# A change to a kernel

A Trainium2 kernel in Tile for eight cores. Each change is traced through the code before it is run; then its result is given, and at the end why.

## The inputs

From the reference program:

~~~python
D_MODEL = 2048
BATCH = 1
SEQ = 256
DEPTH = 2
N_MIXERS = 2
N_MOBA = (DEPTH + 1) // 2
N_RET = DEPTH // 2
MOBA_HEAD_DIM = 128
MOBA_HEADS = D_MODEL // MOBA_HEAD_DIM
MOBA_BLOCK = 256
MOBA_TOPK = 3
MOBA_Q_CHUNK = 32
ROPE_THETA = 10000.0
RET_HEADS = max(4, D_MODEL // 256)
RET_QK_DIM = D_MODEL // RET_HEADS
RET_V_DIM = 2 * D_MODEL // RET_HEADS
RET_CHUNK = 256
GN_EPS = 1e-5
FFN_DIM = 256 * ((8 * D_MODEL // 3 + 255) // 256)
CONV_WIDTH = 3
LN_EPS = 1e-5
DEEPNORM_ALPHA = (2 * DEPTH) ** 0.25
DEEPNORM_BETA = (8 * DEPTH) ** -0.25
PAD_MULT = math.lcm(MOBA_BLOCK, RET_CHUNK, MOBA_Q_CHUNK)
kernel_name = "moba_retnet_convffn_deepnorm_hybrid"
_drawn_inputs = setup_float32
def setup_float32(seed: int = 0) -> dict:
    key = jax.random.key(0)
    ks = jax.random.split(key, 14)
    D, F = D_MODEL, FFN_DIM
    nrm = lambda k, shape, scale: jax.random.normal(k, shape, jnp.float32) * scale
    return {
        "x": nrm(ks[0], (BATCH, SEQ, D), 1.0),
        "moba_wqkv": nrm(ks[1], (N_MOBA, D, 3 * D), D ** -0.5),
        "moba_wo": nrm(ks[2], (N_MOBA, D, D), D ** -0.5 * DEEPNORM_BETA),
        "ret_wq": nrm(ks[3], (N_RET, D, RET_HEADS * RET_QK_DIM), D ** -0.5),
        "ret_wk": nrm(ks[4], (N_RET, D, RET_HEADS * RET_QK_DIM), D ** -0.5),
        "ret_wv": nrm(ks[5], (N_RET, D, RET_HEADS * RET_V_DIM), D ** -0.5),
        "ret_wg": nrm(ks[6], (N_RET, D, RET_HEADS * RET_V_DIM), D ** -0.5),
        "ret_wo": nrm(ks[7], (N_RET, RET_HEADS * RET_V_DIM, D),
                      (RET_HEADS * RET_V_DIM) ** -0.5 * DEEPNORM_BETA),
        "ffn_w_in": nrm(ks[8], (DEPTH, D, 2 * F), D ** -0.5),
        "ffn_conv_w": nrm(ks[9], (DEPTH, CONV_WIDTH, 2 * F), CONV_WIDTH ** -0.5),
        "ffn_conv_b": nrm(ks[10], (DEPTH, 2 * F), 0.01),
        "ffn_w_out": nrm(ks[11], (DEPTH, F, D), F ** -0.5 * DEEPNORM_BETA),
        "ln_g": 1.0 + nrm(ks[12], (DEPTH, 2, D), 0.02),
        "ln_b": nrm(ks[13], (DEPTH, 2, D), 0.02),
    }
def setup_float32(seed=0):
    import zlib
    import numpy as np
    out = dict(_drawn_inputs(seed))
    spreads = {}
    factors = {'ffn_conv_b': 8.0}
    for name, (base, spread) in spreads.items():
        noise = np.random.default_rng([zlib.crc32(name.encode()), seed]).standard_normal(out[name].shape)
        drawn = base * np.exp(spread * noise) if base else spread * noise
        out[name] = __import__('jax').numpy.asarray(drawn.astype(out[name].dtype))
    for name, factor in factors.items():
        out[name] = (out[name] * factor).astype(out[name].dtype)
    return out
def setup_inputs():
    return {k: jnp.asarray(v).astype(jnp.bfloat16) for k, v in setup_float32(0).items()}
~~~

## The kernel

This version passes the check below.

~~~python
import ml_dtypes
import numpy as np
from concourse import mybir
import concourse.bass as bass
BF = mybir.dt.bfloat16
F32 = mybir.dt.float32
ACTF = mybir.ActivationFunctionType
ALU = mybir.AluOpType
AX = mybir.AxisListType
GROUPS = [list(range(8))]
D = 2048
FFN = 5632
FC = FFN // 8
ALPHA = 4.0 ** 0.25
NEG = -1.0e30
def input_shard_spec():
    s = ("core_a", "core_b", "hbm")
    return {
        "moba_wo": (None, s, None),
        "ret_wq": (None, None, s),
        "ret_wk": (None, None, s),
        "ret_wv": (None, None, s),
        "ret_wg": (None, None, s),
        "ret_wo": (None, s, None),
        "ffn_w_out": (None, s, None),
    }
def _tables():
    pos = np.arange(256, dtype=np.float32)
    invm = np.float32(10000.0) ** (-np.arange(0, 128, 2, dtype=np.float32) / np.float32(128))
    am = (pos[:, None] * invm[None, :]).astype(np.float32).T
    cm, sm = np.cos(am), np.sin(am)
    cos_m = np.concatenate([cm, cm], 0)
    sin_m = np.concatenate([-sm, sm], 0)
    invr = np.float32(10000.0) ** (-np.arange(0, 256, 2, dtype=np.float32) / np.float32(256))
    ar = (pos[:, None] * invr[None, :]).astype(np.float32).T
    rope = np.stack([cos_m, sin_m, np.cos(ar), np.sin(ar)], 1).astype(np.float32)
    i = np.arange(128)
    mask = np.where(i[None, :] <= i[:, None], 0.0, NEG).astype(np.float32)
    tok = (((i[:, None] % 32) // 8) == (np.arange(32)[None, :] // 8)).astype(np.float32) / 2048.0
    misc = np.concatenate([mask, tok], 1).astype(np.float32)
    ident = np.eye(128).astype(ml_dtypes.bfloat16)
    lg = np.log1p(-np.exp2(-5.0 - np.arange(8, dtype=np.float32))).astype(np.float32)
    n = np.arange(256, dtype=np.float32)
    m = np.arange(128, dtype=np.float32)
    diff = n[None, :] - m[:, None]
    dec = np.where(diff[None] >= 0, np.exp(np.maximum(diff, 0.0)[None] * lg[:, None, None]), 0.0)
    dec = (dec / 16.0).astype(np.float32).reshape(8 * 128, 256)
    return rope, misc, dec, ident
def kernel(tc, ins, outs):
    nc = tc.nc
    x = ins["x"]
    out = outs[0]
    rope_np, misc_np, dec_np, id_np = _tables()
    rope_d = nc.inline_tensor(rope_np)
    misc_d = nc.inline_tensor(misc_np)
    dec_d = nc.inline_tensor(dec_np)
    id_d = nc.inline_tensor(id_np)
    pid = nc.sync.partition_id()
    sync_dep = mybir.DependencyInfo(mybir.DependencyClass.Sync, mybir.DependencyReason.DATA)
    from contextlib import ExitStack
    es = ExitStack()
    with es:
        cst = es.enter_context(tc.sbuf_pool(name="cst", bufs=1))
        wp = es.enter_context(tc.sbuf_pool(name="wp", bufs=1))
        wk = es.enter_context(tc.sbuf_pool(name="wk", bufs=2))
        ex = es.enter_context(tc.sbuf_pool(name="ex", bufs=2))
        ps1 = es.enter_context(tc.psum_pool(name="ps1", bufs=3))
        ps3 = es.enter_context(tc.psum_pool(name="ps3", bufs=3))
        psm = es.enter_context(tc.psum_pool(name="psm", bufs=2))
        chain = []
        lim = [800 * 1024]
        def load(dst, src, small=False):
            i = nc.sync.dma_start(out=dst, in_=src)
            if small:
                return i
            size = 2
            for n in dst.shape:
                size *= n
            tot = size
            for prev, sz in reversed(chain):
                tot += sz
                if tot > lim[0]:
                    tc.add_manual_dep(i.ins, prev.ins.name, sync_dep, reason="dma throttle")
                    break
            chain.append((i, size))
            return i
        xn = [ex.tile([128, D], BF, name=f"xn{h}", tag="b4", bufs=6) for h in range(2)]
        misc = cst.tile([128, 160], F32, name="misc")
        ident = cst.tile([128, 128], BF, name="ident")
        rope = cst.tile([128, 4, 256], F32, name="rope")
        dec = cst.tile([128, 256], F32, name="dec")
        nc.scalar.dma_start(out=ident[:], in_=id_d[:])
        load(xn[0][:, 0:1024], x[0, 0:128, 0:1024])
        nc.scalar.dma_start(out=misc[:], in_=misc_d[:])
        load(xn[0][:, 1024:2048], x[0, 0:128, 1024:2048])
        def w4(name, tag="w4"):
            return wp.tile([128, 2048], BF, name=name, tag=tag, bufs=12 if tag == "w4" else 6)
        def load_rows(ap, name, rows, cols, dyn=None, tag="w4"):
            per = 2048 // cols
            tiles = []
            for k0 in range(0, rows // 128, per):
                t = w4(f"{name}{k0}", tag)
                tv = t[:].rearrange("p (k c) -> p k c", k=per)
                csl = slice(0, cols) if dyn is None else bass.ds(dyn, cols)
                if per > 1:
                    hp = per // 2 if dyn is not None else per // 4
                    for j in range(per // hp):
                        r0 = (k0 + j * hp) * 128
                        load(tv[:, j * hp:(j + 1) * hp, :], ap[r0:r0 + hp * 128, csl].rearrange("(k p) c -> p k c", p=128))
                else:
                    for j in range(4):
                        load(tv[:, 0, j * 512:(j + 1) * 512], ap[k0 * 128:(k0 + 1) * 128, j * 512:(j + 1) * 512])
                tiles.append(tv)
            def acc(k, c0, c1):
                return tiles[k // per][:, k % per, c0:c1]
            return acc
        wqkv = ins["moba_wqkv"][0]
        aq = load_rows(wqkv, "mq", D, 256, pid * 256)
        nc.scalar.dma_start(out=rope[:, 0:2, 0:128], in_=rope_d[:, 0:2, 0:128])
        load(xn[1][:, 0:1024], x[0, 128:256, 0:1024])
        load(xn[1][:, 1024:2048], x[0, 128:256, 1024:2048])
        ak = load_rows(wqkv, "mk", D, 256, pid * 256 + 2048)
        av = load_rows(wqkv, "mv", D, 256, pid * 256 + 4096)
        load(rope[:, 0:2, 128:256], rope_d[:, 0:2, 128:256], small=True)
        awo = load_rows(ins["moba_wo"][0], "mo", 256, 2048)
        hown = []
        for h in range(2):
            t = wk.tile([128, 256], BF, name=f"xo{h}", tag=f"lnhb{h}")
            load(t[:], x[0, bass.ds(pid * 16 + h * 128, 16), :].rearrange("t (c f) -> (t c) f", c=8), small=True)
            hown.append(t)
        lnt = {}
        def load_ln(i, j):
            for nm in ("g", "b"):
                t = cst.tile([128, 256], BF, name=f"ln{nm}{i}{j}", tag=f"ln{nm}", bufs=4)
                src = ins["ln_" + nm][i, j, :].rearrange("(c f) -> c f", c=8).unsqueeze(0).broadcast_to([16, 8, 256])
                load(t[:], src, small=True)
                lnt[(nm, i, j)] = t
        load_ln(0, 0)
        def load_conv(l):
            st = cst.tile([4, 2, FC], BF, name=f"cst{l}", tag="cstage")
            cw = ins["ffn_conv_w"][l].rearrange("q (g f) -> q g f", g=2)
            cb = ins["ffn_conv_b"][l].rearrange("(g f) -> g f", g=2)
            load(st[0:3, :, :], cw[:, :, bass.ds(pid * FC, FC)], small=True)
            load(st[3:4, :, :], cb[:, bass.ds(pid * FC, FC)].unsqueeze(0), small=True)
            return st
        cstage = [load_conv(0), None]
        SPL = [(0, 384), (384, 704)]
        def load_ffn(l):
            wi = ins["ffn_w_in"][l]
            tiles = {}
            for ci, (c0, c1) in enumerate(SPL):
                w = c1 - c0
                for kk in range(0, 16, 4):
                    for gi in range(2):
                        t = wp.tile([128, 4, w], BF, name=f"wi{l}_{ci}_{kk}_{gi}", tag=f"wi{ci}", bufs=8)
                        for q in range(0, 4, 2):
                            r0 = (kk + q) * 128
                            load(t[:, q:q + 2, :], wi[r0:r0 + 256, bass.ds(pid * FC + gi * FFN + c0, w)].rearrange("(k p) c -> p k c", p=128))
                        tiles[(ci, kk // 4, gi)] = t
            return tiles
        def load_wout(l):
            wo = ins["ffn_w_out"][l]
            ts = []
            for k in range(6):
                n = 128 if k < 5 else 64
                t = wp.tile([128, 2048], BF, name=f"wo{l}_{k}", tag="wo", bufs=6)
                for j in range(4):
                    load(t[0:n, j * 512:(j + 1) * 512], wo[k * 128:k * 128 + n, j * 512:(j + 1) * 512])
                ts.append(t)
            return ts
        wi0 = load_ffn(0)
        lim[0] = 900 * 1024
        wo0 = load_wout(0)
        load_ln(0, 1)
        load(rope[:, 2:4, :], rope_d[:, 2:4, :])
        load(dec[:], dec_d[bass.ds(pid * 128, 128), :], small=True)
        rq = load_rows(ins["ret_wq"][0], "rq", D, 256)
        rk = load_rows(ins["ret_wk"][0], "rk", D, 256)
        rv = load_rows(ins["ret_wv"][0], "rv", D, 512)
        rg = load_rows(ins["ret_wg"][0], "rg", D, 512)
        load_ln(1, 0)
        cstage[1] = load_conv(1)
        load_ln(1, 1)
        rwo = load_rows(ins["ret_wo"][0], "ro", 512, 2048, tag="wo")
        wi1 = load_ffn(1)
        wo1 = load_wout(1)
        mask = misc[:, 0:128]
        tokm = misc[:, 128:160]
        nhalf = cst.tile([128, 1], F32, name="nhalf")
        nc.gpsimd.memset(nhalf[:], -0.5)
        def conv_consts(l):
            p = psm.tile([128, 11, 4], BF, name="cps", tag="m")
            st = cstage[l]
            for gi in range(2):
                for i in range(5):
                    nc.tensor.transpose(p[:, gi * 5 + i, :], st[0:4, gi, i * 128:(i + 1) * 128], ident[0:4, 0:4])
                nc.tensor.transpose(p[gi * 64:gi * 64 + 64, 10, :], st[0:4, gi, 640:704], ident[0:4, 0:4])
            t = cst.tile([128, 11, 4], F32, name=f"cw{l}")
            nc.vector.tensor_copy(t[:], p[:])
            return t
        xT = [ex.tile([128, 16, 128], BF, name=f"xT{h}", tag="b4", bufs=6) for h in range(2)]
        def make_xT(h):
            for g in range(0, 16, 8):
                p = psm.tile([128, 8, 128], BF, name="xtp", tag="m")
                for k in range(8):
                    nc.tensor.transpose(p[:, k, :], xn[h][:, (g + k) * 128:(g + k + 1) * 128], ident[:])
                nc.vector.tensor_copy(xT[h][:, g:g + 4, :], p[:, 0:4, :])
                nc.scalar.copy(xT[h][:, g + 4:g + 8, :], p[:, 4:8, :])
        def reduce_scatter(part):
            m = ex.tile([128, 256], BF, name="rsm")
            with tc.collective(replica_groups=GROUPS, shared_outs=[m[:]], shared_ins=[part[:]], sems=1) as cc:
                (r,) = cc.sems
                n = cc.remote_dma_broadcast_einops(
                    m[:], part[:], remote_sem=r, reduce="R (S t) (c f) -> S (t c) f", op=ALU.add,
                    sizes={"S": 8, "t": 16, "c": 8, "f": 256})
                cc.wait_inc(r, n, acquire=[m[:]], acquire_for_writing=[part[:]])
            return m
        def all_gather(src, dst, pat, sizes=None):
            with tc.collective(replica_groups=GROUPS, shared_outs=[dst], sems=1) as cc:
                (r,) = cc.sems
                n = cc.remote_dma_broadcast_einops(dst, src, remote_sem=r, repeat=pat, sizes=sizes)
                cc.wait_inc(r, n, acquire=[dst])
        def exchange(i, j, h, mode, box):
            m = reduce_scatter(box["part", h])
            yield
            if mode == "out":
                dst = ex.tile([128, 2048], BF, name="fin", tag="b4", bufs=6)
                pat, sizes = "R (t c) f -> S (R t) (c f)", {"R": 8, "t": 16, "c": 8, "f": 256}
            else:
                dst = ex.tile([128, 8, 256], BF, name=f"hT{h}", tag="b4", bufs=6)
                pat, sizes = "R p f -> S p R f", None
            with tc.collective(replica_groups=GROUPS, shared_outs=[dst[:]], sems=1) as cc:
                (r,) = cc.sems
                s = wk.tile([128, 2], F32, name="lns")
                z = wk.tile([128, 2, 32], F32, name="lnz")
                y = wk.tile([128, 256], F32, name="lny")
                nc.vector.scalar_tensor_tensor(y[:], hown[h][:], ALPHA, m[:], op0=ALU.mult, op1=ALU.add, accum_out=s[:, 0:1])
                sq = wk.tile([128, 256], BF, name="lnsq")
                nc.scalar.activation(sq[:], y[:], ACTF.Square, accum_out=s[:, 1:2])
                nc.vector.tensor_scalar(z[:, 0, :], tokm, s[:, 0:1], None, op0=ALU.mult)
                nc.vector.tensor_scalar(z[:, 1, :], tokm, s[:, 1:2], 1e-5 / 32, op0=ALU.mult, op1=ALU.add)
                zt = wk.tile([128, 2, 32], F32, name="lnzt")
                nc.vector.transpose(zt[:].rearrange("p a b -> p (a b)"), z[:].rearrange("p a b -> p (a b)"))
                rr = wk.tile([128, 2], F32, name="lnrr")
                nc.vector.tensor_reduce(rr[:], zt[:], axis=AX.X, op=ALU.add)
                v = wk.tile([128, 1], F32, name="lnv")
                nc.vector.scalar_tensor_tensor(v[:], rr[:, 0:1], rr[:, 0:1], rr[:, 1:2], op0=ALU.mult, op1=ALU.subtract)
                nc.vector.tensor_scalar(v[:], v[:], -1.0, 1e-5, op0=ALU.mult, op1=ALU.max)
                rs = wk.tile([128, 1], F32, name="lnr")
                nc.gpsimd.tensor_tensor(rs[:], v[:], nhalf[:], op=ALU.pow)
                n1 = wk.tile([128, 256], F32, name="lnn")
                nc.vector.scalar_tensor_tensor(n1[:], y[:], rr[:, 0:1], lnt[("g", i, j)][:], op0=ALU.subtract, op1=ALU.mult)
                yield
                hb = wk.tile([128, 256], BF, name="lnhb", tag=f"lnhb{h}")
                nc.vector.scalar_tensor_tensor(hb[:], n1[:], rs[:], lnt[("b", i, j)][:], op0=ALU.mult, op1=ALU.add)
                hown[h] = hb
                if mode == "out":
                    src = hb
                else:
                    yield
                    p = psm.tile([128, 2, 16, 8], BF, name="lntp", tag="m")
                    for s2 in range(2):
                        nc.tensor.transpose(p[:, s2].rearrange("p t c -> p (t c)"), hb[:, s2 * 128:(s2 + 1) * 128], ident[:])
                    src = wk.tile([128, 256], BF, name="lnhs")
                    if mode == "k":
                        ov = src[:].rearrange("p (c s t) -> p s t c", c=8, s=2)
                    else:
                        ov = src[:].rearrange("p (t c s) -> p s t c", c=8, s=2)
                    nc.vector.tensor_copy(ov, p[:])
                n = cc.remote_dma_broadcast_einops(dst[:], src[:], remote_sem=r, repeat=pat, sizes=sizes)
                cc.wait_inc(r, n, acquire=[dst[:]])
            if mode == "out":
                nc.sync.dma_start(out=out[0, h * 128:(h + 1) * 128, :], in_=dst[:])
                return
            box["hT", h] = (hT_k if mode == "k" else hT_t)(dst)
            yield
        def hT_k(dst):
            v = dst[:].rearrange("p r (k t) -> p r k t", k=16)
            return lambda k: v[:, :, k, :]
        def hT_t(dst):
            v = dst[:].rearrange("p r (t k) -> p (r t) k", k=16)
            return lambda k: v[:, :, k]
        def out_proj(h, lhs, rhs, early, late, box):
            part = ex.tile([128, 2048], BF, name="part", tag="b4", bufs=6)
            ks = early + late
            ps = [ps3.tile([128, 512], F32, name="p3") for _ in range(2)]
            def mm(c, p, k):
                nc.tensor.matmul(p[:], lhs(k), rhs(k, c * 512, (c + 1) * 512), start=(k == ks[0]), stop=(k == ks[-1]))
            def evac(c, p):
                if c % 2 == 0:
                    nc.scalar.copy(part[:, c * 512:(c + 1) * 512], p[:])
                else:
                    nc.vector.tensor_copy(part[:, c * 512:(c + 1) * 512], p[:])
            for c in range(2):
                for k in early:
                    mm(c, ps[c], k)
            yield
            for k in late[:-1]:
                for c in range(2):
                    mm(c, ps[c], k)
            for c in range(2):
                mm(c, ps[c], ks[-1])
                evac(c, ps[c])
            for c in range(2, 4):
                p = ps3.tile([128, 512], F32, name="p3")
                for k in ks:
                    mm(c, p, k)
                evac(c, p)
                yield
            box["part", h] = part
        qkT, vt, att = {}, {}, {}
        def moba_qk(h, part, j0=0, j1=32):
            acc = (aq, ak)[part]
            if j0 == 0:
                att["pq", h, part] = ps1.tile([128, 2, 128], F32, name="pqk", tag="s1")
            pq = att["pq", h, part]
            for j in range(j0, j1):
                ti, k = divmod(j, 16)
                nc.tensor.matmul(pq[:, ti, :], acc(k, ti * 128, ti * 128 + 128), xT[h][:, k, :], start=(k == 0), stop=(k == 15))
            if j1 < 32:
                return
            tsl = slice(h * 128, h * 128 + 128)
            cosb = rope[:, 0, tsl].unsqueeze(1).broadcast_to([128, 2, 128])
            sinb = rope[:, 1, tsl].unsqueeze(1).broadcast_to([128, 2, 128])
            sw = wk.tile([128, 2, 128], F32, name="mosw", bufs=2)
            nc.scalar.copy(sw[0:64], pq[64:128])
            nc.scalar.copy(sw[64:128], pq[0:64])
            m1 = wk.tile([128, 2, 128], F32, name="mom1", bufs=2)
            nc.vector.tensor_tensor(m1[:], pq[:], cosb, op=ALU.mult)
            nc.vector.tensor_tensor(sw[:], sw[:], sinb, op=ALU.mult)
            qk = cst.tile([128, 2, 128], BF, name=f"moqk{h}{part}")
            nc.vector.tensor_tensor(qk[:], m1[:], sw[:], op=ALU.add)
            qkT[h, part] = qk
        def moba_v(h, k0, k1):
            if k0 == 0:
                att["pv", h] = ps1.tile([128, 256], F32, name="pv", tag="s1")
            pv = att["pv", h]
            for k in range(k0, k1):
                nc.tensor.matmul(pv[:], xT[h][:, k, :], av(k, 0, 256), start=(k == 0), stop=(k == 15))
            if k1 == 16:
                t = cst.tile([128, 256], BF, name=f"mov{h}")
                nc.scalar.copy(t[:], pv[:])
                vt[h] = t
        def moba_scores(h):
            nk = h + 1
            p = psm.tile([128, 2, 2, 128], F32, name="scps", tag="m")
            for hd in range(2):
                for kb in range(nk):
                    nc.tensor.matmul(p[:, hd, kb, :], qkT[h, 0][:, hd, :], qkT[kb, 1][:, hd, :], start=True, stop=True)
            sc = wk.tile([128, 2, 2, 128], F32, name="sc", bufs=2)
            mb = mask.unsqueeze(1).broadcast_to([128, 2, 128])
            if h == 1:
                nc.scalar.copy(sc[:, :, 0, :], p[:, :, 0, :])
            nc.vector.tensor_tensor(sc[:, :, h, :], p[:, :, h, :], mb, op=ALU.add)
            mx = wk.tile([128, 2], F32, name="mx")
            nc.vector.tensor_reduce(mx[:], sc[:, :, 0:nk, :], axis=AX.XY, op=ALU.max)
            sca = 128.0 ** -0.5
            nc.vector.tensor_scalar(mx[:], mx[:], -sca, None, op0=ALU.mult)
            pe = wk.tile([128, 2, 2, 128], BF, name="pexp", tag="t1k", bufs=6)
            rsum = wk.tile([128, 2], F32, name="rsum")
            for hd in range(2):
                nc.scalar.activation(pe[:, hd, 0:nk, :], sc[:, hd, 0:nk, :], ACTF.Exp, bias=mx[:, hd:hd + 1], scale=sca,
                                     accum_out=rsum[:, hd:hd + 1])
            nc.vector.reciprocal(rsum[:], rsum[:])
            for hd in range(2):
                nc.vector.tensor_scalar(pe[:, hd, 0:nk, :], pe[:, hd, 0:nk, :], rsum[:, hd:hd + 1], None, op0=ALU.mult)
            att["pe", h] = pe
        def moba_pt(h):
            nk = h + 1
            pt = psm.tile([128, 2, 2, 128], BF, name="ptp", tag="m")
            for hd in range(2):
                for kb in range(nk):
                    nc.tensor.transpose(pt[:, hd, kb, :], att["pe", h][:, hd, kb, :], ident[:])
            pts = wk.tile([128, 2, 2, 128], BF, name="pts", tag="t1k", bufs=6)
            nc.vector.tensor_copy(pts[:, :, 0:nk, :], pt[:, :, 0:nk, :])
            att["pts", h] = pts
        def moba_po(h):
            nk = h + 1
            po = psm.tile([128, 2, 128], F32, name="po", tag="m")
            for hd in range(2):
                for kb in range(nk):
                    nc.tensor.matmul(po[:, hd, :], vt[kb][:, hd * 128:(hd + 1) * 128], att["pts", h][:, hd, kb, :],
                                     start=(kb == 0), stop=(kb == nk - 1))
            oT = wk.tile([128, 2, 128], BF, name="oT")
            nc.scalar.copy(oT[:], po[:])
            att["oT", h] = oT
        def moba_out(h, box):
            oT = att["oT", h]
            for _ in out_proj(h, lambda k: oT[:, k, :], lambda k, a, b: awo(k, a, b), [0], [1], box):
                pass
        ubuf = {}
        def ffn(l, h, wi, wo, cw, box):
            hT = box["hT", h]
            if h == 0:
                ub = cst.tile([128, 11, 258], BF, name="ub", tag="ub")
                nc.gpsimd.memset(ub[:, :, 0:2], 0.0)
                ubuf[l] = ub
            ub = ubuf[l]
            t0 = 2 + h * 128
            hid = wk.tile([128, 6, 128], BF, name="hid")
            def lhs(gi, i, k):
                c0 = i * 128
                ci = 0 if c0 < 384 else 1
                c0 -= SPL[ci][0]
                n = min(128, SPL[ci][1] - SPL[ci][0] - c0)
                return wi[(ci, k // 4, gi)][:, k % 4, c0:c0 + n]
            slots = []
            for i in range(5):
                if i == 4:
                    slots.append((10, None))
                slots.append((i, 0))
                slots.append((5 + i, 1))
            c1s, c0s, gts = {}, {}, {}
            def stage1(n):
                ti, gi = slots[n]
                p = ps1.tile([128, 128], F32, name="pu", tag="s1")
                if ti < 10:
                    for k in range(16):
                        nc.tensor.matmul(p[:], lhs(gi, ti % 5, k), hT(k), start=(k == 0), stop=(k == 15))
                else:
                    for g2 in range(2):
                        for k in range(16):
                            nc.tensor.matmul(p[g2 * 64:g2 * 64 + 64, :], lhs(g2, 5, k), hT(k), start=(k == 0), stop=(k == 15))
                nc.scalar.copy(ub[:, ti, t0:t0 + 128], p[:])
                c2 = wk.tile([128, 128], F32, name="c2", bufs=3)
                nc.scalar.activation(c2[:], p[:], ACTF.Identity, bias=cw[:, ti, 3:4], scale=cw[:, ti, 2:3])
                c1 = wk.tile([128, 128], F32, name="c1", bufs=4)
                nc.vector.scalar_tensor_tensor(c1[:], ub[:, ti, t0 - 1:t0 + 127], cw[:, ti, 1:2], c2[:], op0=ALU.mult, op1=ALU.add)
                c1s[n] = c1
            def last(o, ti, c1, a, b):
                nc.vector.scalar_tensor_tensor(o, ub[a:b, ti, t0 - 2:t0 + 126], cw[a:b, ti, 0:1], c1[a:b, :], op0=ALU.mult, op1=ALU.add)
            def stage2(n):
                ti, gi = slots[n]
                if ti < 10:
                    c0 = wk.tile([128, 128], BF, name="c0", bufs=5)
                    last(c0[:], ti, c1s[n], 0, 128)
                    c0s[n] = c0
                else:
                    cg = wk.tile([64, 128], BF, name="cg", bufs=1)
                    cv = wk.tile([64, 128], BF, name="cv", bufs=1)
                    last(cg[:], 10, c1s[n], 0, 64)
                    last(cv[:], 10, c1s[n], 64, 128)
                    c0s[n] = (cg, cv)
            def gelu(n):
                ti, gi = slots[n]
                if ti < 5:
                    gt = wk.tile([128, 128], BF, name="gt", bufs=3)
                    nc.scalar.activation(gt[:], c0s[n][:], ACTF.Gelu_apprx_tanh)
                    gts[ti] = gt
                elif ti == 10:
                    gt = wk.tile([64, 128], BF, name="gt2", bufs=1)
                    nc.scalar.activation(gt[:], c0s[n][0][:], ACTF.Gelu_apprx_tanh)
                    gts[ti] = gt
            def gmul(n):
                ti, gi = slots[n]
                if gi == 1:
                    nc.vector.tensor_tensor(hid[:, ti - 5, :], c0s[n][:], gts[ti - 5][:], op=ALU.mult)
                elif gi is None:
                    nc.vector.tensor_tensor(hid[0:64, 5, :], c0s[n][1][:], gts[10][:], op=ALU.mult)
            for n in range(11):
                stage1(n)
                if n >= 1:
                    stage2(n - 1)
                if n >= 2:
                    gelu(n - 2)
                    if slots[n - 2][1] is not None:
                        gmul(n - 2)
                if n >= 3 and slots[n - 3][1] is None:
                    gmul(n - 3)
                yield
            gmul(8)
            gelu(9)
            stage2(10)
            gmul(10)
            def lo(k):
                return hid[:, k, :] if k < 5 else hid[0:64, 5, :]
            def ro(k, a, b):
                return wo[k][:, a:b] if k < 5 else wo[k][0:64, a:b]
            yield from out_proj(h, lo, ro, [0, 1, 2, 3], [5, 4], box)
        rst = {}
        def retention(h, box):
            hT = box["hT", h]
            pq = ps1.tile([128, 2, 2, 128], F32, name="prq", tag="s1")
            for ti in range(4):
                acc = (rq, rk)[ti // 2]
                o = (ti % 2) * 128
                for k in range(16):
                    nc.tensor.matmul(pq[:, ti // 2, ti % 2, :], acc(k, o, o + 128), hT(k), start=(k == 0), stop=(k == 15))
                yield
            tsl = slice(h * 128, h * 128 + 128)
            m1 = wk.tile([128, 2, 2, 128], F32, name="rom1", bufs=1)
            m2 = wk.tile([128, 2, 2, 128], F32, name="rom2", bufs=1)
            m1f = m1[:].rearrange("p a b t -> p (a b) t")
            m2f = m2[:].rearrange("p a b t -> p (a b) t")
            pqf = pq[:].rearrange("p a b t -> p (a b) t")
            nc.vector.tensor_tensor(m1f, pqf, rope[:, 2, tsl].unsqueeze(1).broadcast_to([128, 4, 128]), op=ALU.mult)
            nc.vector.tensor_tensor(m2f, pqf, rope[:, 3, tsl].unsqueeze(1).broadcast_to([128, 4, 128]), op=ALU.mult)
            qk = cst.tile([128, 2, 2, 128], BF, name=f"rqk{h}")
            nc.vector.tensor_tensor(qk[:, :, 0, :], m1[:, :, 0, :], m2[:, :, 1, :], op=ALU.subtract)
            nc.vector.tensor_tensor(qk[:, :, 1, :], m2[:, :, 0, :], m1[:, :, 1, :], op=ALU.add)
            pv = ps1.tile([128, 512], F32, name="prv", tag="s1")
            for k in range(12):
                nc.tensor.matmul(pv[:], hT(k), rv(k, 0, 512), start=(k == 0), stop=False)
                if k % 4 == 3:
                    yield
            pss = psm.tile([128, 2, 128], F32, name="rss", tag="m")
            rst[h] = [qk, None]
            for mb in range(h + 1):
                for d in range(2):
                    nc.tensor.matmul(pss[:, mb, :], rst[mb][0][:, 1, d, :], qk[:, 0, d, :], start=(d == 0), stop=(d == 1))
            sT = wk.tile([128, 2, 128], BF, name="sT")
            for mb in range(h + 1):
                o = (h - mb) * 128
                nc.vector.tensor_tensor(sT[:, mb, :], pss[:, mb, :], dec[:, o:o + 128], op=ALU.mult)
            for k in range(12, 16):
                nc.tensor.matmul(pv[:], hT(k), rv(k, 0, 512), start=False, stop=(k == 15))
            vt = cst.tile([128, 512], BF, name=f"rvt{h}")
            nc.scalar.copy(vt[:], pv[:])
            rst[h][1] = vt
            yield
            gates = {}
            def gmm(e, k0, k1):
                if k0 == 0:
                    gates["p", e] = ps1.tile([128, 128], F32, name="prg", tag="s1")
                pg = gates["p", e]
                for k in range(k0, k1):
                    nc.tensor.matmul(pg[:], hT(k), rg(k, e * 128, e * 128 + 128), start=(k == 0), stop=(k == 15))
                if k1 == 16:
                    gate = wk.tile([128, 128], BF, name="gate", bufs=4)
                    nc.scalar.activation(gate[:], pg[:], ACTF.Silu)
                    gates[e] = gate
            gmm(0, 0, 16)
            yield
            py = psm.tile([128, 512], F32, name="py", tag="m")
            for mb in range(h + 1):
                nc.tensor.matmul(py[:], sT[:, mb, :], rst[mb][1][:], start=(mb == 0), stop=(mb == h))
            st = wk.tile([128, 6], F32, name="gst")
            nc.vector.bn_stats(st[:], py[:])
            mv = wk.tile([128, 2], F32, name="gmv")
            nc.vector.bn_aggr(mv[:], st[:])
            v = wk.tile([128, 1], F32, name="gv")
            nc.vector.tensor_scalar(v[:], mv[:, 1:2], 1e-5, None, op0=ALU.add)
            rs = wk.tile([128, 1], F32, name="gr")
            nc.gpsimd.tensor_tensor(rs[:], v[:], nhalf[:], op=ALU.pow)
            yn = wk.tile([128, 512], BF, name="yn", tag="t1k", bufs=6)
            nc.vector.tensor_scalar(yn[:], py[:], mv[:, 0:1], rs[:], op0=ALU.subtract, op1=ALU.mult)
            gyT = wk.tile([128, 4, 128], BF, name="gyT", tag="t1k", bufs=6)
            gys = {}
            def gmul(e):
                gy = wk.tile([128, 128], BF, name="gy", bufs=4)
                nc.vector.tensor_tensor(gy[:], yn[:, e * 128:(e + 1) * 128], gates[e][:], op=ALU.mult)
                gys[e] = gy
            def gtr(e):
                pt = psm.tile([128, 128], BF, name="gyp", tag="m")
                nc.tensor.transpose(pt[:], gys[e][:], ident[:])
                nc.scalar.copy(gyT[:, e, :], pt[:])
            gmm(1, 0, 16)
            yield
            gmm(2, 0, 16)
            gmul(0)
            gmul(1)
            yield
            gmm(3, 0, 10)
            gtr(0)
            gtr(1)
            gmul(2)
            gmm(3, 10, 16)
            gmul(3)
            gtr(2)
            op = out_proj(h, lambda k: gyT[:, k, :], lambda k, a, b: rwo(k, a, b), [0, 1], [2, 3], box)
            next(op)
            gtr(3)
            yield
            yield from op
        box = {}
        def steps(g, n):
            for _ in range(n):
                next(g, None)
        def weave(main, side, at):
            at = list(at)
            slot = 0
            for _ in main:
                while at and at[0] <= slot:
                    next(side, None)
                    at.pop(0)
                slot += 1
            for _ in side:
                pass
        E = mybir.EngineType
        with tc.manual_schedule(engines={E.PE, E.Activation, E.DVE, E.Pool}):
            make_xT(0)
            moba_qk(0, 0)
            make_xT(1)
            moba_qk(0, 1)
            moba_qk(1, 0)
            moba_scores(0)
            moba_v(0, 0, 16)
            moba_qk(1, 1, 0, 8)
            moba_pt(0)
            moba_qk(1, 1, 8, 16)
            moba_po(0)
            moba_qk(1, 1, 16, 24)
            moba_out(0, box)
            eA = exchange(0, 0, 0, "k", box)
            next(eA)
            moba_qk(1, 1, 24, 32)
            moba_v(1, 0, 16)
            moba_scores(1)
            cw0 = conv_consts(0)
            moba_pt(1)
            moba_po(1)
            next(eA)
            next(eA)
            moba_out(1, box)
            for _ in eA:
                pass
            eB = exchange(0, 0, 1, "k", box)
            next(eB)
            F = [4, 5, 10]
            R = [5, 6, 8]
            weave(ffn(0, 0, wi0, wo0, cw0, box), eB, [2, 3, 6])
            eA = exchange(0, 1, 0, "t", box)
            next(eA)
            weave(ffn(0, 1, wi0, wo0, cw0, box), eA, F)
            eB = exchange(0, 1, 1, "t", box)
            next(eB)
            cw1 = conv_consts(1)
            weave(retention(0, box), eB, R)
            eA = exchange(1, 0, 0, "k", box)
            next(eA)
            weave(retention(1, box), eA, R)
            eB = exchange(1, 0, 1, "k", box)
            next(eB)
            weave(ffn(1, 0, wi1, wo1, cw1, box), eB, F)
            eA = exchange(1, 1, 0, "out", box)
            next(eA)
            weave(ffn(1, 1, wi1, wo1, cw1, box), eA, F)
            for _ in exchange(1, 1, 1, "out", box):
                pass
~~~

## The check

Each version is built for the chip and then run in the instruction-level simulator with its race detector on. The run must end, and the outputs must be finite and agree with the reference within bounds. A version can fail by a data race, a semaphore race, a deadlock, NaN or inf, wrong values, a read of memory that it has not written, or a refusal by the build. The simulator fills memory that was never written with NaN and refuses most reads of bytes that still belong to an earlier tile. Tile gives a tile its slot at its first write; tiles of one tag take their slots in the order in which the code first writes them, while other ready work may be reordered; a deadlock over slots is found when the kernel is built. The race detector takes semaphore waits and drains, with what follows from them, as order. Queue order serves between TensorE's matmuls and transposes, except in the row-tile case below; on another engine it does not order a compute instruction's write after an earlier compute instruction's read, whatever the distance. It also counts as data races, when nothing orders them, two engines on one PSUM bank and 32-partition quadrant, reads included; two matmuls from different row tiles of one tiling mode into one bank and quadrant; and two Pool instructions in which different Q7 cores both read or both write the same 16 partitions, the cores being counted from each operand's start partition. A wait on an engine's compute instruction covers its earlier compute instructions. Most reads of SBUF or PSUM bytes last written under another tensor's name are refused, padding included.

## Change 1, to the kernel above

~~~diff
--- before.py
+++ after.py
@@ -38,7 +38,8 @@
     mask = np.where(i[None, :] <= i[:, None], 0.0, NEG).astype(np.float32)
     tok = (((i[:, None] % 32) // 8) == (np.arange(32)[None, :] // 8)).astype(np.float32) / 2048.0
     misc = np.concatenate([mask, tok], 1).astype(np.float32)
-    ident = np.eye(128).astype(ml_dtypes.bfloat16)
+    sel = (np.arange(136)[None, :] == (i[:, None] % 16) * 8 + 7).astype(np.float32)
+    ident = np.concatenate([np.eye(128), sel], 1).astype(ml_dtypes.bfloat16)
     lg = np.log1p(-np.exp2(-5.0 - np.arange(8, dtype=np.float32))).astype(np.float32)
     n = np.arange(256, dtype=np.float32)
     m = np.arange(128, dtype=np.float32)
@@ -72,6 +73,8 @@
         def load(dst, src, small=False):
             i = nc.sync.dma_start(out=dst, in_=src)
             if small:
+                if len(chain) >= 3:
+                    tc.add_manual_dep(i.ins, chain[-3][0].ins.name, sync_dep, reason="dma order")
                 return i
             size = 2
             for n in dst.shape:
@@ -84,12 +87,14 @@
                     break
             chain.append((i, size))
             return i
-        xn = [ex.tile([128, D], BF, name=f"xn{h}", tag="b4", bufs=6) for h in range(2)]
+        xn = [wp.tile([128, D], BF, name=f"xn{h}", tag="wo", bufs=6) for h in range(2)]
+        xT = [wp.tile([128, 16, 128], BF, name=f"xT{h}", tag="wo", bufs=6) for h in range(2)]
         misc = cst.tile([128, 160], F32, name="misc")
-        ident = cst.tile([128, 128], BF, name="ident")
+        idsel = cst.tile([128, 264], BF, name="idsel")
+        ident = idsel[:, 0:128]
         rope = cst.tile([128, 4, 256], F32, name="rope")
         dec = cst.tile([128, 256], F32, name="dec")
-        nc.scalar.dma_start(out=ident[:], in_=id_d[:])
+        nc.scalar.dma_start(out=idsel[:], in_=id_d[:])
         load(xn[0][:, 0:1024], x[0, 0:128, 0:1024])
         nc.scalar.dma_start(out=misc[:], in_=misc_d[:])
         load(xn[0][:, 1024:2048], x[0, 0:128, 1024:2048])
@@ -198,12 +203,11 @@
             t = cst.tile([128, 11, 4], F32, name=f"cw{l}")
             nc.vector.tensor_copy(t[:], p[:])
             return t
-        xT = [ex.tile([128, 16, 128], BF, name=f"xT{h}", tag="b4", bufs=6) for h in range(2)]
         def make_xT(h):
             for g in range(0, 16, 8):
                 p = psm.tile([128, 8, 128], BF, name="xtp", tag="m")
                 for k in range(8):
-                    nc.tensor.transpose(p[:, k, :], xn[h][:, (g + k) * 128:(g + k + 1) * 128], ident[:])
+                    nc.tensor.transpose(p[:, k, :], xn[h][:, (g + k) * 128:(g + k + 1) * 128], ident)
                 nc.vector.tensor_copy(xT[h][:, g:g + 4, :], p[:, 0:4, :])
                 nc.scalar.copy(xT[h][:, g + 4:g + 8, :], p[:, 4:8, :])
         def reduce_scatter(part):
@@ -220,17 +224,17 @@
                 (r,) = cc.sems
                 n = cc.remote_dma_broadcast_einops(dst, src, remote_sem=r, repeat=pat, sizes=sizes)
                 cc.wait_inc(r, n, acquire=[dst])
-        def exchange(i, j, h, mode, box):
-            m = reduce_scatter(box["part", h])
-            yield
+        def ln_gather(i, j, h, mode, box, m):
             if mode == "out":
-                dst = ex.tile([128, 2048], BF, name="fin", tag="b4", bufs=6)
-                pat, sizes = "R (t c) f -> S (R t) (c f)", {"R": 8, "t": 16, "c": 8, "f": 256}
+                nd = h + 1
+                pt = 128 // nd
+                dst = [ex.tile([pt, 2048], BF, name="fin", tag="b4", bufs=5) for _ in range(nd)]
+                pat, sizes = "R (t c) f -> S (R t) (c f)", {"R": 8, "t": 16 // nd, "c": 8, "f": 256}
             else:
-                dst = ex.tile([128, 8, 256], BF, name=f"hT{h}", tag="b4", bufs=6)
+                nd = 1
+                dst = [ex.tile([128, 8, 256], BF, name=f"hT{h}", tag="b4", bufs=5)]
                 pat, sizes = "R p f -> S p R f", None
-            with tc.collective(replica_groups=GROUPS, shared_outs=[dst[:]], sems=1) as cc:
-                (r,) = cc.sems
+            with tc.collective(replica_groups=GROUPS, shared_outs=[d[:] for d in dst], sems=nd) as cc:
                 s = wk.tile([128, 2], F32, name="lns")
                 z = wk.tile([128, 2, 32], F32, name="lnz")
                 y = wk.tile([128, 256], F32, name="lny")
@@ -238,11 +242,13 @@
                 sq = wk.tile([128, 256], BF, name="lnsq")
                 nc.scalar.activation(sq[:], y[:], ACTF.Square, accum_out=s[:, 1:2])
                 nc.vector.tensor_scalar(z[:, 0, :], tokm, s[:, 0:1], None, op0=ALU.mult)
+                yield
                 nc.vector.tensor_scalar(z[:, 1, :], tokm, s[:, 1:2], 1e-5 / 32, op0=ALU.mult, op1=ALU.add)
                 zt = wk.tile([128, 2, 32], F32, name="lnzt")
                 nc.vector.transpose(zt[:].rearrange("p a b -> p (a b)"), z[:].rearrange("p a b -> p (a b)"))
                 rr = wk.tile([128, 2], F32, name="lnrr")
                 nc.vector.tensor_reduce(rr[:], zt[:], axis=AX.X, op=ALU.add)
+                yield
                 v = wk.tile([128, 1], F32, name="lnv")
                 nc.vector.scalar_tensor_tensor(v[:], rr[:, 0:1], rr[:, 0:1], rr[:, 1:2], op0=ALU.mult, op1=ALU.subtract)
                 nc.vector.tensor_scalar(v[:], v[:], -1.0, 1e-5, op0=ALU.mult, op1=ALU.max)
@@ -260,20 +266,49 @@
                     yield
                     p = psm.tile([128, 2, 16, 8], BF, name="lntp", tag="m")
                     for s2 in range(2):
-                        nc.tensor.transpose(p[:, s2].rearrange("p t c -> p (t c)"), hb[:, s2 * 128:(s2 + 1) * 128], ident[:])
+                        nc.tensor.transpose(p[:, s2].rearrange("p t c -> p (t c)"), hb[:, s2 * 128:(s2 + 1) * 128], ident)
                     src = wk.tile([128, 256], BF, name="lnhs")
                     if mode == "k":
                         ov = src[:].rearrange("p (c s t) -> p s t c", c=8, s=2)
                     else:
                         ov = src[:].rearrange("p (t c s) -> p s t c", c=8, s=2)
                     nc.vector.tensor_copy(ov, p[:])
-                n = cc.remote_dma_broadcast_einops(dst[:], src[:], remote_sem=r, repeat=pat, sizes=sizes)
-                cc.wait_inc(r, n, acquire=[dst[:]])
+                np_ = 128 // nd
+                ns = [cc.remote_dma_broadcast_einops(d[:], src[q * np_:(q + 1) * np_, :], remote_sem=r, repeat=pat, sizes=sizes)
+                      for q, (d, r) in enumerate(zip(dst, cc.sems))]
+                for d, r, n in zip(dst, cc.sems, ns):
+                    cc.wait_inc(r, n, acquire=[d[:]])
             if mode == "out":
-                nc.sync.dma_start(out=out[0, h * 128:(h + 1) * 128, :], in_=dst[:])
+                ov = out[0, h * 128:(h + 1) * 128, :].rearrange("(R q t) f -> q R t f", R=8, q=nd)
+                for q, d in enumerate(dst):
+                    nc.sync.dma_start(out=ov[q], in_=d[:])
                 return
-            box["hT", h] = (hT_k if mode == "k" else hT_t)(dst)
-            yield
+            box["hT", h] = (hT_k if mode == "k" else hT_t)(dst[0])
+            yield
+        def exchange(i, j, h, mode, box):
+            m = reduce_scatter(box["part", h])
+            yield
+            yield from ln_gather(i, j, h, mode, box, m)
+        def exchange_fast(i, j, h, mode, box):
+            rv = [ex.tile([128, 1024], BF, name="rv", tag="rv", bufs=2) for _ in range(2)]
+            with tc.collective(replica_groups=GROUPS, shared_outs=[t[:] for t in rv], sems=2) as cc:
+                yield
+                part = box["part", h]
+                ns = []
+                for q in range(2):
+                    ns.append(cc.remote_dma_broadcast_einops(
+                        rv[q][:], part[:, q * 1024:(q + 1) * 1024], remote_sem=cc.sems[q],
+                        rearrange="R (S t) f -> S (R t) f", sizes={"R": 8, "S": 8, "t": 16}))
+                    if q == 0:
+                        yield
+                for q in range(2):
+                    cc.wait_inc(cc.sems[q], ns[q], acquire=[rv[q][:]])
+            yield
+            ps = psm.tile([128, 256], F32, name="rsum", tag="m")
+            for c in range(8):
+                nc.tensor.matmul(ps[:], idsel[:, 135 - c:263 - c], rv[c // 4][:, (c % 4) * 256:(c % 4) * 256 + 256],
+                                 start=(c == 0), stop=(c == 7))
+            yield from ln_gather(i, j, h, mode, box, ps)
         def hT_k(dst):
             v = dst[:].rearrange("p r (k t) -> p r k t", k=16)
             return lambda k: v[:, :, k, :]
@@ -281,7 +316,8 @@
             v = dst[:].rearrange("p r (t k) -> p (r t) k", k=16)
             return lambda k: v[:, :, k]
         def out_proj(h, lhs, rhs, early, late, box):
-            part = ex.tile([128, 2048], BF, name="part", tag="b4", bufs=6)
+            part = ex.tile([128, 2048], BF, name="part", tag="b4", bufs=5)
+            box["part", h] = part
             ks = early + late
             ps = [ps3.tile([128, 512], F32, name="p3") for _ in range(2)]
             def mm(c, p, k):
@@ -301,13 +337,17 @@
             for c in range(2):
                 mm(c, ps[c], ks[-1])
                 evac(c, ps[c])
+            yield
             for c in range(2, 4):
                 p = ps3.tile([128, 512], F32, name="p3")
                 for k in ks:
                     mm(c, p, k)
-                evac(c, p)
+                if c == 2:
+                    evac(c, p)
+                else:
+                    nc.scalar.copy(part[:, 1536:1792], p[:, 0:256])
+                    nc.vector.tensor_copy(part[:, 1792:2048], p[:, 256:512])
                 yield
-            box["part", h] = part
         qkT, vt, att = {}, {}, {}
         def moba_qk(h, part, j0=0, j1=32):
             acc = (aq, ak)[part]
@@ -347,7 +387,7 @@
             for hd in range(2):
                 for kb in range(nk):
                     nc.tensor.matmul(p[:, hd, kb, :], qkT[h, 0][:, hd, :], qkT[kb, 1][:, hd, :], start=True, stop=True)
-            sc = wk.tile([128, 2, 2, 128], F32, name="sc", bufs=2)
+            sc = wk.tile([128, 2, 2, 128], F32, name="sc", tag="t2k", bufs=2)
             mb = mask.unsqueeze(1).broadcast_to([128, 2, 128])
             if h == 1:
                 nc.scalar.copy(sc[:, :, 0, :], p[:, :, 0, :])
@@ -370,7 +410,7 @@
             pt = psm.tile([128, 2, 2, 128], BF, name="ptp", tag="m")
             for hd in range(2):
                 for kb in range(nk):
-                    nc.tensor.transpose(pt[:, hd, kb, :], att["pe", h][:, hd, kb, :], ident[:])
+                    nc.tensor.transpose(pt[:, hd, kb, :], att["pe", h][:, hd, kb, :], ident)
             pts = wk.tile([128, 2, 2, 128], BF, name="pts", tag="t1k", bufs=6)
             nc.vector.tensor_copy(pts[:, :, 0:nk, :], pt[:, :, 0:nk, :])
             att["pts", h] = pts
@@ -386,9 +426,8 @@
             att["oT", h] = oT
         def moba_out(h, box):
             oT = att["oT", h]
-            for _ in out_proj(h, lambda k: oT[:, k, :], lambda k, a, b: awo(k, a, b), [0], [1], box):
-                pass
-        ubuf = {}
+            return out_proj(h, lambda k: oT[:, k, :], lambda k, a, b: awo(k, a, b), [0], [1], box)
+        ubuf, mixw = {}, {}
         def ffn(l, h, wi, wo, cw, box):
             hT = box["hT", h]
             if h == 0:
@@ -411,6 +450,12 @@
                 slots.append((i, 0))
                 slots.append((5 + i, 1))
             c1s, c0s, gts = {}, {}, {}
+            if h == 0:
+                mixw[l] = wp.tile([128, 16, 128], BF, name=f"mx{l}", tag="mx", bufs=1)
+            mx = mixw[l]
+            def mix(kk):
+                for gi in range(2):
+                    nc.gpsimd.tensor_copy(mx[:, kk * 4:kk * 4 + 4, gi * 64:gi * 64 + 64], wi[(1, kk, gi)][:, :, 256:320])
             def stage1(n):
                 ti, gi = slots[n]
                 p = ps1.tile([128, 128], F32, name="pu", tag="s1")
@@ -418,9 +463,8 @@
                     for k in range(16):
                         nc.tensor.matmul(p[:], lhs(gi, ti % 5, k), hT(k), start=(k == 0), stop=(k == 15))
                 else:
-                    for g2 in range(2):
-                        for k in range(16):
-                            nc.tensor.matmul(p[g2 * 64:g2 * 64 + 64, :], lhs(g2, 5, k), hT(k), start=(k == 0), stop=(k == 15))
+                    for k in range(16):
+                        nc.tensor.matmul(p[:], mx[:, k, :], hT(k), start=(k == 0), stop=(k == 15))
                 nc.scalar.copy(ub[:, ti, t0:t0 + 128], p[:])
                 c2 = wk.tile([128, 128], F32, name="c2", bufs=3)
                 nc.scalar.activation(c2[:], p[:], ACTF.Identity, bias=cw[:, ti, 3:4], scale=cw[:, ti, 2:3])
@@ -467,6 +511,8 @@
                         gmul(n - 2)
                 if n >= 3 and slots[n - 3][1] is None:
                     gmul(n - 3)
+                if h == 0 and 2 <= n < 6:
+                    mix(n - 2)
                 yield
             gmul(8)
             gelu(9)
@@ -488,8 +534,8 @@
                     nc.tensor.matmul(pq[:, ti // 2, ti % 2, :], acc(k, o, o + 128), hT(k), start=(k == 0), stop=(k == 15))
                 yield
             tsl = slice(h * 128, h * 128 + 128)
-            m1 = wk.tile([128, 2, 2, 128], F32, name="rom1", bufs=1)
-            m2 = wk.tile([128, 2, 2, 128], F32, name="rom2", bufs=1)
+            m1 = wk.tile([128, 2, 2, 128], F32, name="rom1", tag="t2k", bufs=2)
+            m2 = wk.tile([128, 2, 2, 128], F32, name="rom2", tag="t2k", bufs=2)
             m1f = m1[:].rearrange("p a b t -> p (a b) t")
             m2f = m2[:].rearrange("p a b t -> p (a b) t")
             pqf = pq[:].rearrange("p a b t -> p (a b) t")
@@ -552,7 +598,7 @@
                 gys[e] = gy
             def gtr(e):
                 pt = psm.tile([128, 128], BF, name="gyp", tag="m")
-                nc.tensor.transpose(pt[:], gys[e][:], ident[:])
+                nc.tensor.transpose(pt[:], gys[e][:], ident)
                 nc.scalar.copy(gyT[:, e, :], pt[:])
             gmm(1, 0, 16)
             yield
@@ -595,45 +641,51 @@
             moba_qk(1, 0)
             moba_scores(0)
             moba_v(0, 0, 16)
-            moba_qk(1, 1, 0, 8)
+            moba_qk(1, 1, 0, 24)
             moba_pt(0)
-            moba_qk(1, 1, 8, 16)
+            xA = exchange_fast(0, 0, 0, "k", box)
+            next(xA)
+            moba_qk(1, 1, 24, 28)
             moba_po(0)
-            moba_qk(1, 1, 16, 24)
-            moba_out(0, box)
-            eA = exchange(0, 0, 0, "k", box)
-            next(eA)
-            moba_qk(1, 1, 24, 32)
+            moba_qk(1, 1, 28, 32)
+            op = moba_out(0, box)
+            steps(op, 2)
+            next(xA)
+            steps(op, 3)
+            next(xA)
             moba_v(1, 0, 16)
             moba_scores(1)
             cw0 = conv_consts(0)
+            steps(xA, 3)
             moba_pt(1)
+            next(xA)
             moba_po(1)
-            next(eA)
-            next(eA)
-            moba_out(1, box)
-            for _ in eA:
-                pass
+            op = moba_out(1, box)
+            next(op)
+            next(xA)
+            steps(op, 9)
+            next(xA, None)
             eB = exchange(0, 0, 1, "k", box)
             next(eB)
-            F = [4, 5, 10]
-            R = [5, 6, 8]
-            weave(ffn(0, 0, wi0, wo0, cw0, box), eB, [2, 3, 6])
+            F = [5, 6, 7, 8, 11]
+            weave(ffn(0, 0, wi0, wo0, cw0, box), eB, [4, 5, 6, 7, 10])
             eA = exchange(0, 1, 0, "t", box)
             next(eA)
             weave(ffn(0, 1, wi0, wo0, cw0, box), eA, F)
             eB = exchange(0, 1, 1, "t", box)
             next(eB)
             cw1 = conv_consts(1)
-            weave(retention(0, box), eB, R)
+            weave(retention(0, box), eB, F)
             eA = exchange(1, 0, 0, "k", box)
             next(eA)
-            weave(retention(1, box), eA, R)
+            weave(retention(1, box), eA, F)
             eB = exchange(1, 0, 1, "k", box)
             next(eB)
             weave(ffn(1, 0, wi1, wo1, cw1, box), eB, F)
             eA = exchange(1, 1, 0, "out", box)
             next(eA)
-            weave(ffn(1, 1, wi1, wo1, cw1, box), eA, F)
-            for _ in exchange(1, 1, 1, "out", box):
-                pass
+            xB = exchange_fast(1, 1, 1, "out", box)
+            def both():
+                yield from eA
+                yield from xB
+            weave(ffn(1, 1, wi1, wo1, cw1, box), both(), [5, 6, 7, 8, 12, 14])
~~~

### Trace

1. The diff in order.
 - `_tables`: `ident` grows to [128, 264], identity plus a selector `sel` of 136 columns.
 - `load`: small loads gain a Sync edge on `chain[-3]`.
 - `xn[0..1]` leave pool `ex`, tag "b4", for pool `wp`, tag "wo", bufs=6. `xT[0..1]` do the same, with their `tile()` calls moved up.
 - `idsel` replaces the ident tile, and transposes take `ident = idsel[:, 0:128]`.
 - `exchange` splits into `ln_gather` with more yields; "out" mode uses `nd = h + 1` destinations and `nd` semaphores.
 - `exchange_fast` is new: tag "rv" in `ex` (bufs=2), two semaphores, PSUM tile `rsum` in tag "m".
 - "b4" falls from 6 to 5 slots.
 - `out_proj` publishes `box["part", h]` at its start, yields once more, and splits the last evacuation between ScalarE and VectorE.
 - `sc`, `rom1` and `rom2` share tag "t2k", bufs=2.
 - `mx` (tag "mx", bufs=1) is filled by GpSimd and replaces the two 64-column matmul groups.
 - The main schedule is rewoven.

2. Selector. `sel[i, col]` is 1 where col = (i%16)*8+7. `idsel[:, 135 - c:263 - c]` is selector columns 7-c to 134-c. Column m is therefore 1 where m = (i%16)*8 + c. For c=0 the slice is 135:263; for c=3, 132:260; for c=7, 128:256; all lie within 264. Row i of `rv` is (R, t), so eight matmuls sum over R into row t*8+c, which is the "(t c)" layout that `hown` uses. The first has start and the last has stop, in one bank. The arithmetic is right.

3. Small loads. `chain[-3][0].ins.name` names an earlier DMA on the same issuing queue. Every edge points back in code order, so these edges alone close no cycle.

4. Tag "wo". The question is whether six slots can serve the tiles in first-write order. First writes in code order are:
 - `load(xn[0][:, 0:1024], ...)`: slot 1.
 - `load(xn[1][:, 0:1024], ...)`: slot 2.
 - `wo0 = load_wout(0)`: `wo0_0` to `wo0_3` take slots 3 to 6; `wo0_4` and `wo0_5` need two releases.
 - `rwo = load_rows(..., 512, 2048, tag="wo")`: per=1, so four tiles.
 - `wo1 = load_wout(1)`: six tiles.
 - Only then `make_xT(0)`: `nc.vector.tensor_copy(xT[h][:, g:g + 4, :], p[:, 0:4, :])`, the first write of `xT[0]`.
 The `tile()` call of `xT` sits beside that of `xn`, but a slot comes with the first write. `xT[0]` is thus number 2+6+4+6+1 = 19 in the tag and `xT[1]` is number 20.

5. Could `xT[0]` find a slot anyway? Eighteen earlier tiles must receive slots first, so at least thirteen must have been released for number 19. The releases available without `xT` must be listed. `xn[0]` is released after all its transposes in `make_xT(0)`. Those fill "xtp" tiles in tag "m", bufs=2; g=0 and g=8 take both buffers, so PE can finish both groups for h=0 before any copy. At best `xn[0]` frees one slot, for `wo0_4`. `xn[1]` needs `make_xT(1)`, which comes after `moba_qk(0, 0)` in the PE order, and that reads `xT[0]`. No other tile goes: `wo0` is read by `ffn(0, ...)`, which needs `box["hT", 0]`, which needs the attention output, which needs `qkT` from `xT`.

6. The cycle: the copy into `xT[0]` waits for a "wo" slot behind `wo0_5`, `rwo` and `wo1`. `wo0_5` waits for `xn[1]`. `xn[1]` waits for transposes behind `moba_qk(0, 0)`, which waits for `xT[0]`. Even if those transposes ran early and released `xn[1]`, `ro0` would wait for a release of `wo0`, which waits on `ffn(0, ...)` and so on `xT`. In the old code `xn` and `xT` shared "b4" with `part`, `hT` and `fin`, all first written in dataflow order, so no weight stood in front of them. Nothing in the printed lines writes `xT` earlier.

7. `exchange_fast` order. At the first use `steps(op, 2)` runs past the evacuations of c=0,1 before `next(xA)` sends columns 0:1024; `steps(op, 3)` finishes c=2,3 before the second send. At the end, slot 8 of the weave finishes eA and opens xB, slot 12 follows the evacuations of c=0,1, and slot 14 follows c=3. `box["part", 1]` is set by then to the new tile, since `out_proj` starts before the yield of slot 11. Each half has its own semaphore. This closes.

8. "out" gather with h=1: `hb` rows 64q to 64q+63 hold t=8q to 8q+7. The destination is [64, 2048] with rows (R, t), and `"(R q t) f -> q R t f"` puts them at R*16+q*8+t. The DMA pairs [8, 8, 2048] with [64, 2048], which has equal elements, as `load_ln` pairs [16, 8, 256] with [128, 256]. This closes.

9. `ps` as `m` in `ln_gather`: one PSUM input for VectorE, where the Trainium skill allows at most one. `mx`: `wi` columns 256:320 of width 320 are FFN columns 640:704, copied at n=2 to 5 and read at n=8; all SBUF, legal for GpSimd. "t2k" holds 2 x 2 KiB, and `rom1` and `rom2` fit it, `sc` being long done. "b4" loses one slot but also four tiles. The space change is a few hundred bytes.

10. Weighing. Values, layout and operands hold in the other places. The slot order of tag "wo" closes a cycle that no schedule avoids, because the eighteen tiles in front of `xT[0]` include weights that are released only after work depending on `xT[0]`. It would be found when the kernel is built, before any data moves. The forecast is a deadlock over slots.

Verdict before the run: it deadlocks (chance of passing: 17 in 100).

### Result

The version deadlocked.

~~~text
concourse.bass_interp.DeadlockException: Deadlock detected!
Tile wo0_5_249 (needed by I-250, InstDMACopy from kernel.py::74) is waiting for a slot of tag 'wo' of pool 'wp' (bufs=6); all of that tag's slots are held by wo0_0_224, wo0_1_229, wo0_2_234, wo0_3_239, wo0_4_244, xn1_122.
If the tiles on a line above must be live at the same time, raise bufs= for their tag or give some of them another tag.
Core 0, ins I-255, InstDMACopy from kernel.py::74 deadlocked waiting for instruction I-251, InstDMACopy from kernel.py::74 to complete in instruction I-255
Core 0, ins I-257, InstDMACopy from kernel.py::74 deadlocked waiting for instruction I-251, InstDMACopy from kernel.py::74 to complete in instruction I-257
Core 0, ins I-276, InstDMACopy from kernel.py::74 deadlocked waiting for instruction I-267, InstDMACopy from kernels/tile_own_fe
~~~

## Trying a fix

Steps 4 to 6 found it: `wo0_5_249`, needed by I-250, waits for `xn1_122`, while `wo0_0_224` to `wo0_4_244` hold the other five slots of "wo" (bufs=6). `xT` needs first writes before `load_wout(0)`; about 0.1 KiB free forbids a new tag.

~~~diff
--- before.py
+++ after.py
@@ -125,4 +125,6 @@
         load(xn[1][:, 0:1024], x[0, 128:256, 0:1024])
         load(xn[1][:, 1024:2048], x[0, 128:256, 1024:2048])
+        for t in xT:
+            nc.gpsimd.memset(t[:, 0, 0:1], 0.0)
         ak = load_rows(wqkv, "mk", D, 256, pid * 256 + 2048)
         av = load_rows(wqkv, "mv", D, 256, pid * 256 + 4096)
~~~

The memsets place `xT` third and fourth in "wo". `wo0_0` and `wo0_1` follow; the other four weights wait for `xn` and then `xT`, released by `moba_v(1, 0, 16)`, whose own loads come earlier. The copies overwrite the zeros, and Tile orders them after Pool. No space is added. The total of about 207.8 KiB and the never-run exchange shapes remain the risk; passing is likely. Chance of passing: 82 in 100.

The patched version passed the check.

The run confirms that the two memsets cure the cycle, and that the exchanges and the space total pass the check; the patched version was not run on a chip. "`xT` needs first writes before `load_wout(0)`" is stricter than the rule, and it concerns only an `xT` that stays in "wo". By the slot count, `wo0_0` to `wo0_3` could stand in front, because `xT[0]` could then take the slot of `xn[0]` and `xT[1]` that of `xn[1]`. The first writes of `xT` must come before that of `wo0_4`; no such placement was run. Given up is some prefetch room: the loads of `wo0_2` to `wo0_5` wait for `xn` and `xT` to be released, the last of them until after `moba_v(1, 0, 16)`.

## Why change 1 failed

The rule comes from the check's own text: a tile gets its slot at its first write, and tiles of one tag are first written in code order. The change put `xT` into a tag of weights whose loads all stand in front of `make_xT`. Before it, `xT` shared "b4" with activations only, so no weight whose release depends on `xT` could hold its slot back.

On a chip. The build stops while the instructions are being ordered, so no program exists and nothing reaches a chip.

The trace in hindsight. The forecast was right. Steps 4 to 6 decided it. Step 5's remark that `xn[0]` can free one slot is borne out by the holders. Step 7 holds as well: at the first use the opening `next(xA)` only reaches the first yield, `steps(op, 2)` passes the evacuations of c=0,1, and the second `next(xA)` sends columns 0:1024; in the last weave slot 8 finishes `eA` and opens `xB`. The pass of the patched version agrees with steps 2, 7, 8 and 9 as far as the simulator checks them.

To carry over. When a tile is moved to another pool tag, list that tag's tiles by first write in code order, not by `tile()` call, and check that neither the moved tile nor one in front of it waits for a release that depends on the moved tile.
